# A change to a kernel

A Trainium2 kernel in raw Bass. Each change is traced through the code before it is run; then its result is given, and at the end why.

## The inputs

From the reference program:

~~~python
D_MODEL = 1024
BATCH = 1
SEQ = 512
DEPTH = 1
CHUNK = 64
QBLK = 128
N_MIXERS = 4
N_MEM = 256
ATT_HEADS = 16
ATT_HD = D_MODEL // ATT_HEADS
ML_HEADS = 4
ML_DK = D_MODEL // 2 // ML_HEADS
ML_DV = D_MODEL // ML_HEADS
GLA_HEADS = 4
GLA_DK = D_MODEL // 2 // GLA_HEADS
GLA_DV = D_MODEL // GLA_HEADS
GLA_RANK = 16
GLA_TAU = 16.0
XA_HEADS = 4
XA_HD = D_MODEL // XA_HEADS
D_FF = 2816
CONV_W = 3
DN_ALPHA = (2.0 * DEPTH) ** 0.25
DN_BETA = (8.0 * DEPTH) ** -0.25
LN_EPS = 1e-5
RMS_EPS = 1e-6
FOX_F_BIAS = 2.0
ML_F_BIAS = 3.0
SB_IN = 3 * D_MODEL
FOX_IN = 3 * D_MODEL + ATT_HEADS
ML_WIDTHS = [ML_HEADS * ML_DK, ML_HEADS * ML_DK, ML_HEADS * ML_DV, ML_HEADS * ML_DV, ML_HEADS, ML_HEADS]
GLA_WIDTHS = [GLA_HEADS * GLA_DK, GLA_HEADS * GLA_DK, GLA_HEADS * GLA_DV, GLA_HEADS * GLA_DV, GLA_RANK]
F32 = jnp.float32
HEAD_A = 64
N_HEADS_A = 8
C_A = N_HEADS_A * HEAD_A
R_DECAY = 64
R_ICLR = 64
R_VRES = 32
GN_EPS = HEAD_A * 1e-5
C_B = 512
C_C = 512
N_POOL_GROUPS = 4
def setup_inputs(seed=0):
    out = dict(first_inputs(seed))
    for name, value in second_inputs(seed + 1).items():
        if name != "x":
            out[name + "_2"] = value
    return out
def setup_inputs(seed=0):
    import zlib
    import numpy as np
    out = dict(_drawn_inputs(seed))
    spreads = {}
    factors = {'ffn_conv_b': 4.148,
     'rwkv_w_up_2': 28.766,
     'rwkv_a0_2': 4.333,
     'rwkv_k_k_2': 13.595,
     'rwkv_gn_b_2': 7.606,
     'rwkv_k_a_2': 2.693}
    for name, (base, spread) in spreads.items():
        noise = np.random.default_rng([zlib.crc32(name.encode()), seed]).standard_normal(out[name].shape)
        drawn = base * np.exp(spread * noise) if base else spread * noise
        out[name] = __import__('jax').numpy.asarray(drawn.astype(out[name].dtype))
    for name, factor in factors.items():
        out[name] = (out[name] * factor).astype(out[name].dtype)
    return out
~~~

## The kernel

This version passes the check below. Parts that the changes do not touch are left out, as marked.

~~~python
import numpy as np
from contextlib import ExitStack
import concourse.bass as bass
from concourse import mybir
F32 = mybir.dt.float32
F32R = mybir.dt.float32r
ALU = mybir.AluOpType
ACT = mybir.ActivationFunctionType
P = 128
SEQ = 512
MEM = 256
D = 1024
KB = D // P
# ... lines 14 to 16 left out
D_FF = 2816
FFB = D_FF // P
# ... lines 19 to 28 left out
UNIT = 8 * P
# ... lines 30 to 32 left out
U0, _u = {}, 0
for _name, _n in STAGE_UNITS:
    U0[_name] = _u
    _u += _n
UNITS = _u
UNITS_OF = dict(STAGE_UNITS)
DOWN_UNITS = 3
RING = 4
AHEAD = 3
EXTRA = tuple(U0["up"] + n for n in range(4)) + (U0["rwkv"] + 4, U0["rwkv"] + 5)
EXTRA_PLACES = 4
XA_KEYS = [1 + 4 * h + 2 * max(h - 1, 0) for h in range(XA_HEADS)]
# ... lines 45 to 51 stand in the diff
MV_UNITS = [[5, 7, 9, 11], [13, 14, 15, 16]]
FIRST_Q, FIRST_K = 12, 17
# ... lines 54 to 72 left out
LEVELS = [1, 2, 4, 8, 16, 32]
NL = len(LEVELS) - 1
HB = 64
CONST_WIDTHS = [("ident", P), ("mean", P), ("heads", P), ("strict", P),
                ("levels", (len(LEVELS) + 1) * HB), ("scan", SEQ)]
C0, _c = {}, 0
for _name, _n in CONST_WIDTHS:
    C0[_name] = _c
    _c += _n
CONST = _c
POOL_WINDOWS = (2, 4, 8, 16)
REGION = {0: (0, 512), 3: (512, 128), 1: (640, 384), 2: (1024, 256)}
SCORES = 1280
QUERIES = {3: (0, 512), 2: (512, 384), 0: (896, 128), 1: (1024, 256)}
QB = KB // 2
HS = SEQ // 2
PE_TILES, POOL_TILES, DVE_TILES = (1, 3, 5), (0, 2, 4), (6, 7)
OUT_PLACE = PE_TILES + POOL_TILES + DVE_TILES
def build_block(nc, w, xT, memT, vec, const, small, pool_count, outT):
    ctx = ExitStack()
    with ctx:
        def sem(name):
            return ctx.enter_context(nc.semaphore(name))
        def at(name, shape, kb, dt=F32):
            assert -2 * RING <= kb and BASE + int(kb * 1024) + 4 * int(np.prod(shape[1:])) <= nc.sbuf_usable_end, name
            return nc.alloc_sbuf_tensor_at(name, shape, dt, offset=BASE + int(kb * 1024))
        BASE = SCRATCH + 128 + 2 * RING * 1024
        w_lo = at("w_lo", [P, RING, UNIT], -2 * RING, F32R)
        stage = at("stage", [P, RING, UNIT], -2 * RING)
        w_hi = at("w_hi", [P, RING, UNIT], 2 * RING, F32R)
        H = at("H", [P, KB, SEQ], 32)
        x_hi = at("x_hi", [P, KB, SEQ], 48, F32R)
        x_lo = at("x_lo", [P, KB, SEQ], 64, F32R)
        Y = at("Y", [P, KB, SEQ], 80)
        con = at("con", [P, C0["levels"]], 96)
# ... lines 108 to 115 left out
        A0 = 115.5
# ... lines 117 to 147 left out
        soft_sum = at("soft_sum", [P, XA_HEADS, NS], A0 + 80.25)
        f_hi = at("f_hi", [P, FFB, SEQ], A0, F32R)
# ... lines 150 to 155 stand in the diff
        gcol = at("gcol", [P, 5, KB], A0 + 96)
        gmean = at("gmean", [P, 3], A0 + 96.25)
# ... lines 158 to 164 left out
        levels = at("levels", [P, len(LEVELS) + 1, HB], 26)
        scan_keep = at("scan_keep", [P, SEQ], 29.5)
# ... lines 167 to 220 left out
        s_hi = [at(f"s_hi{n}", [P, UNIT // 2], kb, F32R) for n, kb in enumerate(S_AT)]
        s_lo = [at(f"s_lo{n}", [P, UNIT // 2], kb + 2, F32R) for n, kb in enumerate(S_AT)]
        s_val = [at(f"s_val{n}", [P, UNIT // 2], kb + 2) for n, kb in enumerate(S_AT)]
        gates = at("gates", [P, 4, SEQ], A0 + 80)
        bt = at("bt", [P, 4, SEQ], 105.5)
# ... lines 226 to 231 stand in the diff
            return 4 + 2 * (j % 2) + part
        def SIG_MADE(part, j):
            return 4 * (j // 2) + 2 * part + j % 2 + 1
# ... lines 235 to 242 left out
        def V(name, j=0):
            return vcol[:, bass.ds(V0[name] + j, 1)]
        ident = C("ident")
# ... lines 246 to 260 left out
        UP_HALVES = 4
# ... lines 262 to 265 left out
        HALF = [slice(0, SEQ // 2), slice(SEQ // 2, SEQ)]
# ... lines 267 to 272 left out
        landed = [sem(f"landed{j}") for j in range(RING)]
# ... lines 274 to 278 left out
        whi_made = sem("whi_made")
        wlo_made = sem("wlo_made")
        unit_done = sem("unit_done")
        evac = sem("evac")
# ... lines 283 to 288 left out
        EV0 = {}
# ... lines 290 to 294 left out
        CREDIT = 2
# ... lines 296 to 306 left out
        BEFORE = {s: {n: sum(list(c.values())[:k]) for k, n in enumerate(c)} for s, c in EACH.items()}
# ... lines 308 to 320 left out
        h_made = sem("h_made")
# ... lines 322 to 344 left out
        ff_conv = sem("ff_conv")
        ff_tap = sem("ff_tap")
        ff_sig = sem("ff_sig")
# ... lines 348 to 353 stand in the diff
        rw_shifted_s = sem("rw_shifted")
# ... lines 355 to 367 left out
        levels_in_s = sem("levels_in")
# ... lines 369 to 421 left out
        t_made_s = sem("t_made")
        t_hi_s = sem("t_hi")
        t_lo_s = sem("t_lo")
        st_sum_s = sem("st_sum")
        st_hi_s = sem("st_hi")
        st_lo_s = sem("st_lo")
        st_done_s = sem("st_done")
        st_copy_s = sem("st_copy")
# ... lines 430 to 499 left out
        def _(pe):
            pe.sem_inc(unit_done, CREDIT)
            def product(out, u, slot, hi, lo, ready=None, blocks=8, k0=0, last_k=None, done=True, between=None):
                pe.wait_ge(wlo_made, 2 * u + 1)
                for k in range(blocks):
                    if k == 4:
                        pe.wait_ge(wlo_made, 2 * u + 2)
                    if between is not None and k in between:
                        between[k]()
                    if ready is not None:
                        pe.wait_ge(*ready(k))
                    if slot is None:
                        wh, wl = unit_hi(u)[:, k * P:(k + 1) * P], unit_lo(u)[:, k * P:(k + 1) * P]
                    else:
                        wh, wl = w_hi[:, slot, k * P:(k + 1) * P], w_lo[:, slot, k * P:(k + 1) * P]
                    first = k0 + k == 0
                    end = k0 + k == (blocks - 1 if last_k is None else last_k)
                    pe.matmul(out, wl, hi(k), start=first, stop=False)
                    pe.matmul(out, wh, lo(k), start=False, stop=False)
                    mm = pe.matmul(out, wh, hi(k), start=False, stop=end)
                if done:
                    mm.then_inc(unit_done, 1)
# ... lines 522 to 777 left out
            def xo_half(t, half, between):
                u, o = U0["xo"] + t, ps[:, XO_BANK[half][t], HALF[half]]
                for k in range(KB):
# ... lines 781 to 784 left out
                    wh, wl = unit_hi(u)[:, k * P:(k + 1) * P], unit_lo(u)[:, k * P:(k + 1) * P]
# ... lines 786 to 794 left out
                tile("xo", t, o_rows, o_rows_lo)
# ... lines 796 to 800 left out
            def halves(u0, banks, key, half, order, ahead):
# ... lines 802 to 811 left out
                for at_n, (n, k) in enumerate(order):
# ... lines 813 to 815 left out
                    if first_n[n] == at_n and not half:
                        pe.wait_ge(wlo_made, 2 * u + 1)
                    if k == 4 and not half:
                        pe.wait_ge(wlo_made, 2 * u + 2)
# ... lines 820 to 831 left out
            pe.wait_ge(evac, EV0["up"] + CREDIT)
            halves(U0["up"], range(UP_BANKS), "xo", 0, UP_FIRST,
                   {UP_FIRST.index((2, 0)): xo_y_read(9),
                    UP_FIRST.index((3, 0)): xo_y_read(10),
                    UP_FIRST.index((0, 5)): lambda: xo_sums(1, [0]),
                    UP_FIRST.index((0, 6)): lambda: xo_sums(1, [1])})
# ... lines 838 to 851 stand in the diff
                            lambda k: f_hi[:, 8 * c + k, :], lambda k: f_lo[:, 8 * c + k, :],
                            (lambda k: (ff_made, 8 * c + k + 3)) if first else None,
                            blocks=min(8, FFB - 8 * c), k0=8 * c, last_k=FFB - 1,
                            between=between if c == DOWN_UNITS - 1 else None)
            pe.wait_ge(ff_conv, UP_BANKS + 2 * FFB - 3)
            down_tile(0, U0["down"], 0, first=True)
            pe.wait_ge(ff_conv, UP_BANKS + 2 * FFB)
            pe.wait_ge(evac, EV0["down"] + CREDIT)
# ... lines 860 to 867 left out
            def joint_early():
                for at_n, src in ((MU, acc), (VAR, acc2), (GB, acc5), (GY, acc4), (ROOT2, acc3)):
                    pe.matmul(joint_place(1, at_n), C("mean"), src[:, HALF[1]], start=at_n in (MU, GB, GY), stop=False,
                              skip_group_check=True)
            def joint_late(src, table):
                for at_n, m in table:
                    pe.matmul(joint_place(1, at_n), m, src, start=False, stop=True, skip_group_check=True).then_inc(sums_done, 1)
# ... lines 875 to 880 left out
            def down_half(half):
                for c in range(DOWN_UNITS):
                    u = U0["down"] + DOWN_UNITS * (KB - 1) + c
                    for k in range(min(8, FFB - 8 * c)):
# ... lines 885 to 889 left out
                        wh, wl = unit_hi(u)[:, k * P:(k + 1) * P], unit_lo(u)[:, k * P:(k + 1) * P]
# ... lines 891 to 1159 left out
            def conv_blocks(j, k0, k1):
# ... lines 1161 to 1163 left out
                for k in range(k0, k1):
                    if k in (0, 4):
                        pe.wait_ge(wlo_made, 2 * u + 1 + k // 4)
                    wh, wl = w_hi[:, u % RING, k * P:(k + 1) * P], w_lo[:, u % RING, k * P:(k + 1) * P]
# ... lines 1168 to 1216 left out
            for j in range(CA):
                for c in range(2):
                    b = U0["pool"] + 2 * j + c
                    pe.wait_ge(evac, EV0["pool"] + 2 * j + c + CREDIT - 1)
# ... lines 1221 to 1230 left out
            def x_quarter(r, c):
                return lambda k: x_hi[:, QB * r + k, HALF[c]], lambda k: x_lo[:, QB * r + k, HALF[c]]
            def t_quarter(n):
                return lambda k: t_hi[n][:, k, :], lambda k: t_lo[n][:, k, :]
            def gate_pair(p, b, i=0, first=False):
                left, right = (slice(0, UNIT // 2), slice(UNIT // 2, UNIT))
                hi0, lo0, hi1, lo1 = (t[:, (b + d) % RING, :] for d in range(2) for t in (w_hi, w_lo))
# ... lines 1238 to 1244 stand in the diff
                pe.wait_ge(wlo_made, 24 * i + (2 * b + 2))
# ... lines 1246 to 1266 stand in the diff
                    pe.wait_ge(evac, EV0["branch"] + d + CREDIT - 1)
                    product(ps[:, b % 2 if d == 0 else 1 - b % 2, :], b + d, (b + d) % RING, x_rows, x_rows_lo)
                    if d == 0:
                        mix(CA - 1)
            def step(n, m, b, i=0, opening=None):
# ... lines 1272 to 1278 left out
                pe.wait_ge(wlo_made, 24 * i + 2 * (b + 3))
                slot = (b + 2) % RING
                for d in range(2):
                    for k in range(4):
                        kk = 4 * d + k
                        wh, wl = w_hi[:, slot, kk * P:(kk + 1) * P], w_lo[:, slot, kk * P:(kk + 1) * P]
                        hi, lo = ys_hi[:, CA * n + k, :], ys_lo[:, CA * n + k, :]
# ... lines 1286 to 1301 left out
        def _(act):
            act.preload_act_table_set("sigmoid_and_others")
            act.sem_inc(evac, CREDIT)
            def split_hi(b, i=0, step=0, parts=range(2)):
                if b in EXTRA:
                    act.wait_ge(extra_in[EXTRA.index(b) % EXTRA_PLACES], 16 * (EXTRA.index(b) // EXTRA_PLACES + 1))
                else:
                    beside = len([u for u in EXTRA if u < b and u % RING == b % RING])
                    act.wait_ge(landed[b % RING], 16 * (step // RING) * i + 16 * (b // RING + 1 - beside))
                for part in parts:
                    cols = slice(part * UNIT // 2, (part + 1) * UNIT // 2)
                    act.activation(unit_hi(b)[:, cols], unit_stage(b)[:, cols], ACT.Copy).then_inc(whi_made, 1)
# ... lines 1314 to 1341 left out
            def take_mem(u, bank, at=MEM):
                act.wait_ge(unit_done, u + CREDIT + 1)
                act.activation(mem_k[:, MK_UNITS.index(u), :], ps[:, bank, at:at + MEM], ACT.Copy).then_inc(evac, 1)
# ... lines 1345 to 1374 left out
                act.activation(o_hi[:, g, :], ps[:, bank, :], ACT.Copy).then_inc(sb_ohi, 1)
# ... lines 1376 to 1383 stand in the diff
                act.activation(norm_tile(n, "sqv")[:, p, :], Y[:, k, :], ACT.Square).then_inc(sq_made, 1)
# ... lines 1385 to 1401 left out
            def scale_shift(n):
                v = KB * NORMS[n]
                with act.Fori(0, KB) as k:
                    act.wait_ge(normed, k + 1 + BEFORE["normed"][n])
                    shift = V("ln_b", v + k)
                    act.activation(x_hi[:, k, :], Y[:, k, :], ACT.Identity, bias=shift).then_inc(xhi_made, 1)
                    act.activation(H[:, k, :], Y[:, k, :], ACT.Identity, bias=shift).then_inc(h_made, 1)
# ... lines 1409 to 1459 left out
            def xo_shift(half, k):
                cols, shift = HALF[half], V("ln_b", KB * NORMS["xo"] + k)
                act.wait_ge(normed, KB * half + k + 1 + BEFORE["normed"]["xo"])
                act.activation(x_hi[:, k, cols], Y[:, k, cols], ACT.Identity, bias=shift).then_inc(xhi_made, 1)
                act.activation(H[:, k, cols], Y[:, k, cols], ACT.Identity, bias=shift).then_inc(h_made, 1)
# ... lines 1465 to 1482 left out
            for k in range(KB):
# ... lines 1484 to 1521 stand in the diff
                if k >= 2:
# ... lines 1523 to 1541 left out
            def h_made_of(half, k):
                act.wait_ge(normed, KB * half + k + 1 + BEFORE["normed"]["down"])
                act.activation(H[:, k, HALF[half]], Y[:, k, HALF[half]], ACT.Identity,
                               bias=V("ln_b", KB * NORMS["down"] + k)).then_inc(h_made, 1)
            def x_hi_of(half, k):
                act.wait_ge(x_scaled, KB * half + k + 1)
                act.activation(x_hi[:, k, HALF[half]], Y[:, k, HALF[half]], ACT.Copy).then_inc(xhi_made, 1)
# ... lines 1549 to 1761 left out
            for j in range(CA):
                act.activation(rw_L[:, j, :], rw_L[:, j, :], ACT.Identity, bias=V("gn_b", j)).then_inc(gn_act_s, 1)
# ... lines 1764 to 1775 left out
            for j in range(4, 16):
# ... lines 1777 to 1785 left out
                if j == 8:
# ... lines 1787 to 1793 stand in the diff
            act.wait_ge(cv_lo_s, CA - 1)
# ... lines 1795 to 1815 left out
            def pair_hi(u, part):
                slot, cols = u % RING, slice(part * UNIT // 2, (part + 1) * UNIT // 2)
# ... lines 1818 to 1828 stand in the diff
                g = gates[:, 2 * (m % 2) + d, :]
# ... lines 1830 to 1845 left out
                third_hi(b + 4, 1)
# ... lines 1847 to 1859 stand in the diff
                    split_hi(b + 4)
# ... lines 1861 to 1918 left out
        def _(pool):
            def split_lo(b, i=0, step=0, parts=range(2)):
                for part in parts:
                    cols = slice(part * UNIT // 2, (part + 1) * UNIT // 2)
                    pool.wait_ge(whi_made, 2 * step * i + (2 * b + part + 1))
                    pool.tensor_tensor(unit_lo(b)[:, cols], unit_stage(b)[:, cols], unit_hi(b)[:, cols].bitcast(F32),
                                       ALU.subtract).then_inc(wlo_made, 1)
# ... lines 1926 to 1932 left out
            def split_x(n):
                with pool.Fori(0, KB) as k:
                    pool.wait_ge(h_made, k + 1 + BEFORE["h_made"][n])
# ... lines 1936 to 1944 left out
            def up_x_lo(half, k):
                pool.wait_ge(h_made, KB * half + k + 1 + BEFORE["h_made"]["xo"])
                pool.wait_ge(xhi_made, KB * half + k + 1 + BEFORE["xhi_made"]["xo"])
                pool.tensor_tensor(x_lo[:, k, HALF[half]], H[:, k, HALF[half]], x_hi[:, k, HALF[half]].bitcast(F32),
                                   ALU.subtract).then_inc(x_ready, 1)
            for half in range(2):
                for k in range(KB):
# ... lines 1952 to 1974 stand in the diff
                pool.tensor_tensor(x_lo[:, k, HALF[half]], Y[:, k, HALF[half]], x_hi[:, k, HALF[half]].bitcast(F32),
# ... lines 1976 to 2069 left out
            for j in range(CA):
                for c in range(2):
                    split_lo(U0["pool"] + 2 * j + c + AHEAD)
                    if j and c == 0:
                        pool_lo(j - 1)
            def pair_lo(p, n):
                u, part, after = ((0, 0, 3), (1, 1, 1), (0, 1, 4), (1, 0, 2))[n]
# ... lines 2077 to 2083 stand in the diff
                for n in range(4):
                    pair_lo(p, n)
            for p in range(2 * QB):
# ... lines 2087 to 2110 left out
            for half in range(2):
                for n, k in enumerate(POOL_TILES):
                    pool.wait_ge(fin0_s, KB // 2 * half + k // 2 + 1)
                    pool.tensor_tensor(outs[:, half, 3 + n, :], H[:, k, HALF[half]], Y[:, k, HALF[half]], ALU.add).then_inc(fin_p, 1)
        @block.vector
        def _(dve):
# ... lines 2117 to 2367 left out
            for k in range(KB):
                xo_scale(1, k)
                if k + 3 < KB:
# ... lines 2371 to 2390 stand in the diff
            link(dve.tensor_tensor(gcol[:, 0, :], lng, lng, ALU.mult))
            link(dve.scalar_tensor_tensor(out=gcol[:, 1, :], in0=lng, scalar=-2.0, in1=lnb, op0=ALU.mult, op1=ALU.mult))
# ... lines 2393 to 2601 left out
            def conv_out(t):
                B, Cc, Uu = (cb[:, t % 2, n, :] for n in range(3))
                tap = lambda n: V("conv_w", n * CA + t)
# ... lines 2605 to 2639 left out
            def whole(n, r, c):
                link(dve.tensor_tensor(t_val[n][:], x_hi[:, QB * r:QB * r + QB, HALF[c]].bitcast(F32),
                                       x_lo[:, QB * r:QB * r + QB, HALF[c]].bitcast(F32), ALU.add))
            def t_sums():
                whole(3, 0, 0)
# ... lines 2645 to 2659 stand in the diff
            conv_out(2)
            t_lows()
# ... lines 2662 to 2664 left out
            dve.sem_inc(st_sum_s, 4)
            dve.sem_inc(st_hi_s, 3)
            dve.sem_inc(st_lo_s, 3)
            dve.sem_inc(st_done_s, 4)
            dve.sem_inc(st_copy_s, 3)
            def pool_out(j):
                B = cb[:, j % 2, :, :]
                dve.wait_ge(pl_mm_s, j + 1)
                dve.wait_ge(evac, EV0["pool"] + 2 * j + 2 + CREDIT)
# ... lines 2674 to 2676 left out
            for j in range(CA):
                src = cb[:, j % 2, 0, :]
                dve.wait_ge(evac, EV0["pool"] + 2 * j + 1 + CREDIT)
# ... lines 2680 to 2691 left out
            def pair_sums(p):
                u = U0["branch"] + 3 * p
                A11, A12, A21, A22 = (stage[:, (u + d) % RING, h * UNIT // 2:(h + 1) * UNIT // 2] for d in range(2) for h in range(2))
# ... lines 2695 to 2716 stand in the diff
                g1 = gates[:, 2 * (p % 2) + 1, :].rearrange("p (h n) -> p h n", n=HS)
                dve.wait_ge(unit_done, U0["branch"] + 3 * p + 2 + CREDIT)
                dve.tensor_tensor(g1, g1, quarter[:, 4:5, :].to_broadcast([P, 2, HS]), ALU.add).then_inc(st_out_s, 1)
            pool_out(CA - 1)
            def taken(p):
# ... lines 2722 to 2726 left out
                for d in range(2):
                    g = 2 * (m % 2) + d
                    dve.wait_ge(evac, EV0["branch"] + 2 * p + d + 1 + CREDIT)
# ... lines 2730 to 2767 left out
def lay_out(i):
# ... lines 2769 to 2776 left out
    up = in_tiles(f(i["ffn_up"])[0])
    up = np.stack([up[:FFB], up[FFB:]], 1).reshape(2 * FFB, P, UNIT)
# ... lines 2779 to 2790 left out
    first = np.zeros((UNITS_OF["sb"], P, UNIT), np.float32)
# ... lines 2792 to 2794 left out
    first[V_UNITS], first[MV_UNITS] = values, mem_values
# ... lines 2796 to 2809 left out
    const = np.concatenate([
        np.eye(P, dtype=f32), np.full((P, P), 1.0 / D, f32), (r // HD_A == c // HD_A).astype(f32),
        (r < c).astype(f32),
        *[((r % HB // b % 2 == 0) & (c[:, :HB] // b == r % HB // b + 1)).astype(f32) for b in LEVELS],
        (r % HB == c[:, :HB]).astype(f32),
        np.broadcast_to((t % CH != 0).astype(f32), (P, SEQ))], 1)
# ... lines 2816 to 2833 left out
~~~

## The check

Each version is built for the chip and then run in the instruction-level simulator with its race detector on. The run must end, and the outputs must be finite and agree with the reference within bounds. A version can fail by a data race, a semaphore race, a deadlock, NaN or inf, wrong values, a read of memory that it has not written, or a refusal by the build. The simulator fills memory that was never written with NaN and refuses most reads of bytes that still belong to an earlier tile. The race detector takes semaphore waits and drains, with what follows from them, as order. Queue order serves between TensorE's matmuls and transposes, except in the row-tile case below; on another engine it does not order a compute instruction's write after an earlier compute instruction's read, whatever the distance. It also counts as data races, when nothing orders them, two engines on one PSUM bank and 32-partition quadrant, reads included; two matmuls from different row tiles of one tiling mode into one bank and quadrant; and two Pool instructions in which different Q7 cores both read or both write the same 16 partitions, the cores being counted from each operand's start partition. A wait on an engine's compute instruction covers its earlier compute instructions. Most reads of SBUF or PSUM bytes last written under another tensor's name are refused, padding included.

## Change 1, to the kernel above

~~~diff
--- before.py
+++ after.py
@@ -45,7 +45,7 @@
 XA_VALUES = [2 + 4 * min(h + 2, XA_HEADS) + 2 * h for h in range(XA_HEADS)]
 LAG = 4
 UP_BANKS = 4
-UP_TURN = UP_BANKS * AHEAD
+UP_SEVENTHS = tuple(range(5, 20, 2))
 WIDE = KB // 2
 GROUPS = D // SEQ
 V_UNITS = [[0, 1, 2, 3], [4, 6, 8, 10]]
@@ -150,6 +150,14 @@
         f_lo = at("f_lo", [P, FFB, SEQ], A0 + 44, F32R)
         conv = at("conv", [P, 4, SEQ], 88)
         gate_t = at("gate_t", [P, 2, SEQ], 105.5)
+        UT_AT = ((24, 28), (80, 84), (A0 + 88, A0 + 92), (A0 + 40, A0 + 84))
+        ut_hi = [at(f"ut_hi{n}", [P, QB, HS], hi, F32R) for n, (hi, lo) in enumerate(UT_AT)]
+        ut_lo = [at(f"ut_lo{n}", [P, QB, HS], lo, F32R) for n, (hi, lo) in enumerate(UT_AT)]
+        ut_val = [at(f"ut_val{n}", [P, QB, HS], lo) for n, (hi, lo) in enumerate(UT_AT)]
+        US_AT = ((101.5, 103.5), (109.5, 111.5), (A0 + 96, 113.5))
+        us_hi = [at(f"us_hi{n}", [P, UNIT // 2], hi, F32R) for n, (hi, lo) in enumerate(US_AT)]
+        us_lo = [at(f"us_lo{n}", [P, UNIT // 2], lo, F32R) for n, (hi, lo) in enumerate(US_AT)]
+        us_val = [at(f"us_val{n}", [P, UNIT // 2], lo) for n, (hi, lo) in enumerate(US_AT)]
         acc3 = at("acc3", [P, SEQ], A0 + 90)
         acc4 = at("acc4", [P, SEQ], A0 + 92)
         acc5 = at("acc5", [P, SEQ], A0 + 94)
@@ -226,6 +234,17 @@
         outs = at("outs", [P, 2, KB, SEQ // 2], 48)
         ps = ctx.enter_context(nc.psum_tensor("ps", [P, 8, 512], F32))
         quarter = ps[:].rearrange("p b (q n) -> p (b q) n", n=HS)
+        UX0, UX1, UY0, UY1, UE = 9, 10, 13, 14, 15
+        SEVENTHS = len(UP_SEVENTHS)
+        flat = ps[:].rearrange("p b n -> p (b n)")
+        def up_bank(t):
+            p = t // 2
+            return 2 * (p // 2 % 2) + t % 2 if p >= UP_SEVENTHS[0] and p % 2 == 0 else t % UP_BANKS
+        def up_row(t):
+            if t // 2 in UP_SEVENTHS:
+                first = (UX0, UY0)[t % 2] * HS
+                return flat[:, first:first + SEQ]
+            return ps[:, up_bank(t), :]
         def s_place(n, p):
             return (0, 1 + p % 2, 3)[n]
         def LORA_BANK(part, j):
@@ -348,6 +367,7 @@
         ff_f = sem("ff_f")
         ff_hi = sem("ff_hi")
         ff_made = sem("ff_made")
+        us_add = sem("us_add")
         rw_cols_s = sem("rw_cols")
         rw_f_s = sem("rw_f")
         rw_kk_s = sem("rw_kk")
@@ -838,14 +858,50 @@
             halves(U0["up"], range(UP_BANKS), "xo", 1, UP_SECOND, {})
             for l in range(UP_HALVES, UP_BANKS):
                 product(ps[:, l, :], U0["up"] + l, (U0["up"] + l) % RING, x_rows, x_rows_lo)
-            def up_product(t, i=0):
-                pe.wait_ge(ff_conv, UP_TURN * i + (t + 1))
-                product(ps[:, t % UP_BANKS, :], UP_TURN * i + (U0["up"] + t), (U0["up"] + t) % RING, x_rows, x_rows_lo)
-            with pe.Fori(0, (2 * FFB - UP_BANKS) // UP_TURN) as i:
-                for t in range(UP_BANKS, UP_BANKS + UP_TURN):
-                    up_product(t, i)
-            for t in range(UP_BANKS + (2 * FFB - UP_BANKS) // UP_TURN * UP_TURN, 2 * FFB):
-                up_product(t)
+            def up_product(t):
+                pe.wait_ge(ff_conv, t + 1)
+                product(ps[:, up_bank(t), :], U0["up"] + t, (U0["up"] + t) % RING, x_rows, x_rows_lo)
+            def up_seventh(n, wh, wl, hi, lo, start=False):
+                out = quarter[:, n, :]
+                for k in range(QB):
+                    cols = slice(k * P, (k + 1) * P)
+                    pe.matmul(out, wl[:, cols], hi[:, k, :], start=start and k == 0, stop=False, skip_group_check=True)
+                    pe.matmul(out, wh[:, cols], lo[:, k, :], start=False, stop=False, skip_group_check=True)
+                    mm = pe.matmul(out, wh[:, cols], hi[:, k, :], start=False, stop=(k == QB - 1), skip_group_check=True)
+                return mm
+            def up_pair(p):
+                n, b = UP_SEVENTHS.index(p), U0["up"] + 2 * p
+                left, right = slice(0, UNIT // 2), slice(UNIT // 2, UNIT)
+                hi0, lo0, hi1, lo1 = (t[:, (b + d) % RING, :] for d in range(2) for t in (w_hi, w_lo))
+                B11, B21, B22 = ([t[:, QB * r:QB * r + QB, HALF[c]] for t in (x_hi, x_lo)] for r, c in ((0, 0), (1, 0), (1, 1)))
+                T1, T2, T3, T4 = ([ut_hi[j][:], ut_lo[j][:]] for j in range(4))
+                pe.wait_ge(ff_conv, UP_BANKS + 2 * p - 2)
+                pe.wait_ge(wlo_made, 2 * b + 1)
+                up_seventh(UX0, hi0[:, left], lo0[:, left], *B11, start=True).then_inc(st_done_s, 1)
+                if n == 0:
+                    pe.wait_ge(t_lo_s, 4)
+                pe.wait_ge(st_lo_s, 3 * n + 1)
+                up_seventh(UE, us_hi[0][:], us_lo[0][:], *T1, start=True).then_inc(st_done_s, 1)
+                pe.wait_ge(st_lo_s, 3 * n + 2)
+                pe.wait_ge(st_copy_s, 4 * n + 1)
+                up_seventh(UX1, us_hi[1][:], us_lo[1][:], *T2).then_inc(st_done_s, 1)
+                pe.wait_ge(wlo_made, 2 * b + 2)
+                up_seventh(UX0, hi0[:, right], lo0[:, right], *B21)
+                pe.wait_ge(wlo_made, 2 * b + 4)
+                pe.wait_ge(st_copy_s, 4 * n + 3)
+                up_seventh(UY0, hi1[:, left], lo1[:, left], *T3).then_inc(st_done_s, 1)
+                pe.wait_ge(st_lo_s, 3 * n + 3)
+                up_seventh(UX1, us_hi[2][:], us_lo[2][:], *B22).then_inc(unit_done, 1)
+                pe.wait_ge(st_copy_s, 4 * n + 4)
+                up_seventh(UY0, hi1[:, right], lo1[:, right], *T4).then_inc(unit_done, 1)
+            for n in (UX1, UY0):
+                pe.matmul(quarter[:, n, :], ident, con[:, 0:HS], start=True, stop=True)
+            for p in range(UP_HALVES // 2, FFB):
+                if p in UP_SEVENTHS:
+                    up_pair(p)
+                else:
+                    for t in (2 * p, 2 * p + 1):
+                        up_product(t)
             def down_tile(t, u, bank, first=False, between=None):
                 for c in range(DOWN_UNITS):
                     product(ps[:, bank, :], u + c, (u + c) % RING,
@@ -1238,7 +1294,7 @@
                 A, Dq, Cq, B = (quarter[:, n, :] for n in (1, 2, 3, 4))
                 if first:
                     pe.wait_ge(pl_out_s, CA - 1)
-                    pe.wait_ge(t_lo_s, 4)
+                    pe.wait_ge(t_lo_s, 4 + 4)
                 pe.wait_ge(st_out_s, 8 * i + (2 * p + 2))
                 pe.wait_ge(wlo_made, 24 * i + (2 * b + 1))
                 seventh(B, hi0[:, left], lo0[:, left], *x_quarter(0, 0), start=True).then_inc(st_done_s, 1)
@@ -1246,21 +1302,21 @@
                 if first:
                     pe.wait_ge(evac, EV0["branch"] + 2 + CREDIT)
                 seventh(Dq, hi1[:, right], lo1[:, right], *t_quarter(3), start=True)
-                pe.wait_ge(st_lo_s, 12 * i + (3 * p + 1))
+                pe.wait_ge(st_lo_s, 3 * SEVENTHS + 12 * i + (3 * p + 1))
                 n = s_place(0, p)
                 seventh(Cq, s_hi[n], s_lo[n], *t_quarter(0)).then_inc(st_done_s, 1)
                 pe.wait_ge(wlo_made, 24 * i + (2 * b + 3))
                 seventh(A, hi0[:, right], lo0[:, right], *x_quarter(1, 0), start=True).then_inc(unit_done, 1)
-                pe.wait_ge(st_lo_s, 12 * i + (3 * p + 2))
-                pe.wait_ge(st_copy_s, 12 * i + (3 * p + 1))
+                pe.wait_ge(st_lo_s, 3 * SEVENTHS + 12 * i + (3 * p + 2))
+                pe.wait_ge(st_copy_s, 4 * SEVENTHS + 12 * i + (3 * p + 1))
                 n = s_place(1, p)
                 seventh(B, s_hi[n], s_lo[n], *t_quarter(1)).then_inc(st_done_s, 1)
-                pe.wait_ge(st_lo_s, 12 * i + (3 * p + 3))
-                pe.wait_ge(st_copy_s, 12 * i + (3 * p + 2))
+                pe.wait_ge(st_lo_s, 3 * SEVENTHS + 12 * i + (3 * p + 3))
+                pe.wait_ge(st_copy_s, 4 * SEVENTHS + 12 * i + (3 * p + 2))
                 n = s_place(2, p)
                 seventh(Cq, s_hi[n], s_lo[n], *x_quarter(1, 1)).then_inc(st_done_s, 1)
                 pe.wait_ge(wlo_made, 24 * i + (2 * b + 4))
-                pe.wait_ge(st_copy_s, 12 * i + (3 * p + 3))
+                pe.wait_ge(st_copy_s, 4 * SEVENTHS + 12 * i + (3 * p + 3))
                 seventh(B, hi1[:, left], lo1[:, left], *t_quarter(2)).then_inc(unit_done, 1)
             def gate_units(b):
                 for d in range(2):
@@ -1376,8 +1432,6 @@
             for g in range(PAIRS):
                 pair(g)
             act.preload_act_table_set("natural_log_exp_and_others")
-            act.dma_start(levels[:], const[:, C0["levels"]:C0["scan"]].rearrange("p (l n) -> p l n", n=HB)).then_inc(levels_in_s, 16)
-            act.dma_start(scan_keep[:], const[:, C0["scan"]:CONST]).then_inc(levels_in_s, 16)
             def square_of(n, k, p):
                 act.wait_ge(y_made, k + (1 + CREDIT + BEFORE["y_made"][n]))
                 act.wait_ge(acc2_made, max(k - 1, 0) + BEFORE["acc2_made"][n])
@@ -1484,38 +1538,96 @@
                 xo_shift(1, k)
             split_hi(U0["up"] + 4)
             act.preload_act_table_set("gelu_apprx_tanh_and_others")
-            def ff_taken(t, i=0):
-                p = UP_TURN // 2 * i + t // 2
+            def ff_taken(t):
+                p = t // 2
                 act.wait_ge(ff_made, p + 1)
-                act.wait_ge(unit_done, UP_TURN * i + (U0["up"] + t + CREDIT + 1))
-                act.activation(conv[:, t % UP_BANKS, :], ps[:, t % UP_BANKS, :], ACT.Identity,
+                if p in UP_SEVENTHS:
+                    act.wait_ge(us_add, 2 * UP_SEVENTHS.index(p) + 2)
+                act.wait_ge(unit_done, U0["up"] + t + CREDIT + 1)
+                act.activation(conv[:, t % UP_BANKS, :], up_row(t), ACT.Identity,
                                scale=V("ffn_conv", (4 + t % 2) * FFB + p),
                                bias=V("ffn_conv_b", (t % 2) * FFB + p)).then_inc(evac, 1)
-            def ff_gelu(t, i=0):
-                l = t % UP_BANKS
-                act.wait_ge(ff_conv, UP_TURN * i + (t + UP_BANKS))
+            def ff_gelu(p):
+                l = (2 * p + 1) % UP_BANKS
+                act.wait_ge(ff_conv, UP_BANKS + 2 * p + 1)
                 act.activation(gate_t[:, l // 2, :], conv[:, l - 1, :], ACT.Gelu_apprx_tanh).then_inc(ff_sig, 1)
-            def ff_top(t, i=0):
-                p = UP_TURN // 2 * i + t // 2
+            def ff_top(p):
                 act.wait_ge(ff_f, p + 3)
-                act.activation(f_hi[:, p, :], conv[:, t % UP_BANKS, :], ACT.Copy).then_inc(ff_hi, 1)
-            def ff_unit(t, i=0):
+                act.activation(f_hi[:, p, :], conv[:, 2 * p % UP_BANKS, :], ACT.Copy).then_inc(ff_hi, 1)
+            def ff_unit(t):
                 if t > 2:
-                    split_hi(U0["up"] + t + 2, i, UP_TURN)
-                ff_taken(t, i)
+                    split_hi(U0["up"] + t + 2)
+                ff_taken(t)
                 if t % 2:
-                    ff_gelu(t, i)
+                    ff_gelu(t // 2)
                 elif t:
-                    ff_top(t - 2, i)
-            for t in range(UP_BANKS):
+                    ff_top(t // 2 - 1)
+            def up_half_hi(t, part):
+                b = U0["up"] + t
+                cols = slice(part * UNIT // 2, (part + 1) * UNIT // 2)
+                beside = len([u for u in EXTRA if u < b and u % RING == b % RING])
+                act.wait_ge(landed[b % RING], 16 * (b // RING + 1 - beside))
+                act.activation(w_hi[:, b % RING, cols], stage[:, b % RING, cols], ACT.Copy).then_inc(whi_made, 1)
+            def up_sum_hi(p, n):
+                act.wait_ge(st_sum_s, 4 * UP_SEVENTHS.index(p) + (1, 3, 4)[n])
+                act.activation(us_hi[n][:], us_val[n][:], ACT.Copy).then_inc(st_hi_s, 1)
+            def up_copy(p, n):
+                i = UP_SEVENTHS.index(p)
+                to, of = ((UX1, UX0), (None, UE), (UY0, UX1), (UY1, UY0))[n]
+                if n == 1:
+                    act.wait_ge(ff_made, p + 1)
+                act.wait_ge(st_done_s, 4 * i + n + 1)
+                act.activation(conv[:, 2 * p % UP_BANKS, 0:HS] if n == 1 else quarter[:, to, :], quarter[:, of, :],
+                               ACT.Copy).then_inc(st_copy_s, 1)
+            def up_t_hi(n):
+                act.wait_ge(t_made_s, n + 1)
+                act.activation(ut_hi[n][:], ut_val[n][:], ACT.Copy).then_inc(t_hi_s, 1)
+            def beside_plain(p):
+                if p - 1 in UP_SEVENTHS:
+                    ff_taken(2 * p - 2)
+                    ff_taken(2 * p - 1)
+                up_half_hi(2 * p + 2, 0)
+                up_half_hi(2 * p + 2, 1)
+                up_half_hi(2 * p + 3, 1)
+                if p - 1 in UP_SEVENTHS:
+                    ff_gelu(p - 1)
+                up_sum_hi(p + 1, 0)
+                up_sum_hi(p + 1, 1)
+                act.wait_ge(st_sum_s, 4 * UP_SEVENTHS.index(p + 1) + 2)
+                up_half_hi(2 * p + 3, 0)
+                up_sum_hi(p + 1, 2)
+                ff_taken(2 * p)
+                ff_top(p - 1)
+            def beside_sevenths(p):
+                ff_taken(2 * p - 1)
+                up_half_hi(2 * p + 2, 0)
+                up_copy(p, 0)
+                up_half_hi(2 * p + 2, 1)
+                up_copy(p, 1)
+                ff_gelu(p - 1)
+                up_copy(p, 2)
+                up_half_hi(2 * p + 3, 0)
+                ff_top(p - 1)
+                up_copy(p, 3)
+                up_half_hi(2 * p + 3, 1)
+            for t in range(2 * UP_SEVENTHS[0] - 2):
                 ff_unit(t)
-            with act.Fori(0, (2 * FFB - UP_BANKS) // UP_TURN) as i:
-                for t in range(UP_BANKS, UP_BANKS + UP_TURN):
-                    ff_unit(t, i)
-            for t in range(UP_BANKS + (2 * FFB - UP_BANKS) // UP_TURN * UP_TURN, 2 * FFB):
+                if t in (5, 6):
+                    up_t_hi(2 * (t - 5))
+                    up_t_hi(2 * (t - 5) + 1)
+            for p in UP_SEVENTHS:
+                beside_plain(p - 1)
+                beside_sevenths(p)
+            last_p = UP_SEVENTHS[-1]
+            ff_taken(2 * last_p)
+            ff_taken(2 * last_p + 1)
+            ff_gelu(last_p)
+            for t in range(2 * last_p + 2, 2 * FFB):
                 ff_unit(t)
-            ff_top(2 * FFB - 2)
+            ff_top(FFB - 1)
             split_hi(U0["down"] + 2)
+            act.dma_start(levels[:], const[:, C0["levels"]:C0["scan"]].rearrange("p (l n) -> p l n", n=HB)).then_inc(levels_in_s, 16)
+            act.dma_start(scan_keep[:], const[:, C0["scan"]:CONST]).then_inc(levels_in_s, 16)
             act.preload_act_table_set("natural_log_exp_and_others")
             def down_square(k, cols, n):
                 act.wait_ge(y_made, n + 1 + CREDIT + BEFORE["y_made"]["down"])
@@ -1787,7 +1899,7 @@
                     act.dma_start(pool_n[:], pool_count).then_inc(pooln_in_s, 16)
                 if j == 13:
                     for n in range(4):
-                        act.wait_ge(t_made_s, n + 1)
+                        act.wait_ge(t_made_s, n + 5)
                         act.activation(t_hi[n][:], t_val[n][:], ACT.Copy).then_inc(t_hi_s, 1)
                 if c == 3:
                     conv_hi(t - 1)
@@ -1818,11 +1930,11 @@
                 act.wait_ge(landed[slot], 16 * (u // RING + 1 - len([v for v in EXTRA if v % RING == slot])))
                 act.activation(w_hi[:, slot, cols], stage[:, slot, cols], ACT.Copy).then_inc(whi_made, 1)
             def sum_hi(n, p):
-                act.wait_ge(st_sum_s, 4 * p + (1, 3, 4)[n])
+                act.wait_ge(st_sum_s, 4 * SEVENTHS + 4 * p + (1, 3, 4)[n])
                 at_n = s_place(n, p)
                 act.activation(s_hi[at_n][:], s_val[at_n][:], ACT.Copy).then_inc(st_hi_s, 1)
             def third_hi(u, p):
-                act.wait_ge(st_sum_s, 4 * p + 2)
+                act.wait_ge(st_sum_s, 4 * SEVENTHS + 4 * p + 2)
                 pair_hi(u, 0)
             def gate(m, p, d):
                 act.wait_ge(st_out_s, 2 * p + d + 3)
@@ -1847,13 +1959,13 @@
             def step(m, p):
                 b, g = U0["branch"] + 3 * p, 2 * (m % 2)
                 act.wait_ge(br_taken_s, 2 * p + 1)
-                act.wait_ge(st_done_s, 4 * p + 1)
+                act.wait_ge(st_done_s, 4 * SEVENTHS + 4 * p + 1)
                 act.activation(gates[:, g, 0:HS], quarter[:, 4, :], ACT.Copy).then_inc(st_copy_s, 1)
                 split_hi(b + 2)
                 act.wait_ge(br_taken_s, 2 * p + 2)
-                act.wait_ge(st_done_s, 4 * p + 2)
+                act.wait_ge(st_done_s, 4 * SEVENTHS + 4 * p + 2)
                 act.activation(gates[:, g + 1, :], ps[:, 1, :], ACT.Copy).then_inc(st_copy_s, 1)
-                act.wait_ge(st_done_s, 4 * p + 3)
+                act.wait_ge(st_done_s, 4 * SEVENTHS + 4 * p + 3)
                 act.activation(gates[:, g, HS:SEQ], quarter[:, 4, :], ACT.Copy).then_inc(st_copy_s, 1)
                 if p == 3 * QB - 1:
                     split_hi(b + 3)
@@ -1952,23 +2064,37 @@
                     up_x_lo(half, k)
             split_lo(U0["up"] + 4)
             pool.sem_inc(ff_made, 2)
-            def ff_low(p, slot):
+            def ff_low(p):
                 pool.wait_ge(ff_hi, p + 1)
-                pool.tensor_tensor(f_lo[:, p, :], conv[:, slot, :], f_hi[:, p, :].bitcast(F32),
+                pool.tensor_tensor(f_lo[:, p, :], conv[:, 2 * p % UP_BANKS, :], f_hi[:, p, :].bitcast(F32),
                                    ALU.subtract).then_inc(ff_made, 1)
-            def ff_unit(t, i=0):
+            def ff_unit(t):
                 if t and t % 2 == 0:
-                    ff_low(UP_TURN // 2 * i + t // 2 - 1, (t - 2) % UP_BANKS)
+                    ff_low(t // 2 - 1)
                 if t > 1:
-                    split_lo(U0["up"] + t + AHEAD, i, UP_TURN)
-            for t in range(UP_BANKS):
+                    split_lo(U0["up"] + t + AHEAD)
+            def up_pair_lo(p):
+                b = U0["up"] + 2 * p
+                for n, (d, part, after) in enumerate(((0, 0, 3), (0, 1, 4), (1, 1, 1), (1, 0, 2))):
+                    pool.wait_ge(st_sum_s, 4 * UP_SEVENTHS.index(p) + after)
+                    slot, cols = (b + d) % RING, slice(part * UNIT // 2, (part + 1) * UNIT // 2)
+                    pool.wait_ge(whi_made, 2 * b + n + 1)
+                    pool.tensor_tensor(w_lo[:, slot, cols], stage[:, slot, cols], w_hi[:, slot, cols].bitcast(F32),
+                                       ALU.subtract).then_inc(wlo_made, 1)
+            first_t = 2 * UP_SEVENTHS[0]
+            for t in range(first_t - 3):
                 ff_unit(t)
-            with pool.Fori(0, (2 * FFB - UP_BANKS) // UP_TURN) as i:
-                for t in range(UP_BANKS, UP_BANKS + UP_TURN):
-                    ff_unit(t, i)
-            for t in range(UP_BANKS + (2 * FFB - UP_BANKS) // UP_TURN * UP_TURN, 2 * FFB):
+            for p in UP_SEVENTHS:
+                up_pair_lo(p)
+                ff_low(p - 2)
+                split_lo(U0["up"] + 2 * p + 2)
+                ff_low(p - 1)
+                split_lo(U0["up"] + 2 * p + 3)
+            last_t = 2 * UP_SEVENTHS[-1] + 2
+            split_lo(U0["up"] + last_t + 2)
+            for t in range(last_t, 2 * FFB):
                 ff_unit(t)
-            ff_low(FFB - 1, (2 * FFB - 2) % UP_BANKS)
+            ff_low(FFB - 1)
             splits(U0["down"] + AHEAD, DOWN_UNITS * KB - AHEAD + 1)
             def x_lo_of(half, k):
                 pool.wait_ge(xhi_made, KB * half + k + 1 + BEFORE["xhi_made"]["pre"])
@@ -2077,7 +2203,7 @@
                 b = U0["branch"] + 3 * p
                 slot, cols = (b + u) % RING, slice(part * UNIT // 2, (part + 1) * UNIT // 2)
                 pool.wait_ge(whi_made, 2 * b + n + 1)
-                pool.wait_ge(st_sum_s, 4 * p + after)
+                pool.wait_ge(st_sum_s, 4 * SEVENTHS + 4 * p + after)
                 pool.tensor_tensor(w_lo[:, slot, cols], stage[:, slot, cols], w_hi[:, slot, cols].bitcast(F32),
                                    ALU.subtract).then_inc(wlo_made, 1)
             def pair_los(p):
@@ -2371,20 +2497,86 @@
                     xo_centre(1, k + 3)
             dve.sem_inc(ff_conv, UP_BANKS)
             dve.sem_inc(ff_f, 2)
-            with dve.Fori(0, FFB // 2) as i:
-                for j in range(UP_BANKS):
-                    p = 2 * i + j // 2
-                    tap = lambda c: V("ffn_conv", (2 * c + j % 2) * FFB + p)
-                    dve.wait_ge(evac, UP_BANKS * i + (EV0["up"] + j + CREDIT + 1))
-                    dve.scalar_tensor_tensor(out=conv[:, j, 1:SEQ], in0=ps[:, j, 0:SEQ - 1], scalar=tap(1),
-                                             in1=conv[:, j, 1:SEQ], op0=ALU.mult, op1=ALU.add).then_inc(ff_tap, 1)
-                    dve.wait_ge(ff_tap, UP_BANKS * i + (j + 1))
-                    dve.scalar_tensor_tensor(out=conv[:, j, 2:SEQ], in0=ps[:, j, 0:SEQ - 2], scalar=tap(0),
-                                             in1=conv[:, j, 2:SEQ], op0=ALU.mult, op1=ALU.add).then_inc(ff_conv, 1)
-                    if j % 2:
-                        dve.wait_ge(ff_conv, UP_BANKS * i + (j + 5))
-                        dve.wait_ge(ff_sig, p + 1)
-                        dve.tensor_tensor(conv[:, j - 1, :], conv[:, j, :], gate_t[:, j // 2, :], ALU.mult).then_inc(ff_f, 1)
+            def taps(t):
+                p, j, row = t // 2, t % UP_BANKS, up_row(t)
+                tap = lambda c: V("ffn_conv", (2 * c + t % 2) * FFB + p)
+                dve.wait_ge(evac, EV0["up"] + t + CREDIT + 1)
+                dve.scalar_tensor_tensor(out=conv[:, j, 1:SEQ], in0=row[:, 0:SEQ - 1], scalar=tap(1),
+                                         in1=conv[:, j, 1:SEQ], op0=ALU.mult, op1=ALU.add).then_inc(ff_tap, 1)
+                dve.wait_ge(ff_tap, t + 1)
+                dve.scalar_tensor_tensor(out=conv[:, j, 2:SEQ], in0=row[:, 0:SEQ - 2], scalar=tap(0),
+                                         in1=conv[:, j, 2:SEQ], op0=ALU.mult, op1=ALU.add).then_inc(ff_conv, 1)
+            def gated(p):
+                j = (2 * p + 1) % UP_BANKS
+                dve.wait_ge(ff_conv, UP_BANKS + 2 * p + 2)
+                dve.wait_ge(ff_sig, p + 1)
+                dve.tensor_tensor(conv[:, j - 1, :], conv[:, j, :], gate_t[:, j // 2, :], ALU.mult).then_inc(ff_f, 1)
+            def h_quarter(r, c):
+                return H[:, QB * r:QB * r + QB, HALF[c]]
+            def up_t(n):
+                if n == 0:
+                    dve.wait_ge(h_made, 2 * KB + BEFORE["h_made"]["xo"])
+                if n >= 2:
+                    dve.wait_ge(t_made_s, n - 1)
+                a, b = ((h_quarter(0, 1), h_quarter(0, 0)), (h_quarter(1, 1), ut_val[0][:]), (h_quarter(1, 1), h_quarter(0, 1)),
+                        (h_quarter(1, 0), ut_val[1][:]))[n]
+                if n == 1:
+                    dve.wait_ge(t_made_s, 1)
+                if n == 3:
+                    dve.wait_ge(t_made_s, 2)
+                dve.tensor_tensor(ut_val[n][:], a, b, ALU.subtract).then_inc(t_made_s, 1)
+            def up_t_low(n):
+                dve.wait_ge(t_hi_s, n + 1)
+                if n < 2:
+                    dve.wait_ge(t_made_s, 4)
+                dve.tensor_tensor(ut_lo[n][:], ut_val[n][:], ut_hi[n][:].bitcast(F32), ALU.subtract).then_inc(t_lo_s, 1)
+            def up_sums(p):
+                n, u = UP_SEVENTHS.index(p), U0["up"] + 2 * p
+                A11, A12, A21, A22 = (stage[:, (u + d) % RING, h * UNIT // 2:(h + 1) * UNIT // 2] for d in range(2) for h in range(2))
+                S1, S2, S4 = (us_val[j][:] for j in range(3))
+                dve.wait_ge(whi_made, 2 * u + 3)
+                if n:
+                    dve.wait_ge(unit_done, u - 2 + CREDIT)
+                dve.tensor_tensor(S1, A21, A22, ALU.add).then_inc(st_sum_s, 1)
+                dve.wait_ge(st_sum_s, 4 * n + 1)
+                dve.tensor_tensor(A21, A11, A21, ALU.subtract).then_inc(st_sum_s, 1)
+                dve.tensor_tensor(S2, S1, A11, ALU.subtract).then_inc(st_sum_s, 1)
+                dve.wait_ge(st_sum_s, 4 * n + 3)
+                dve.tensor_tensor(S4, A12, S2, ALU.subtract).then_inc(st_sum_s, 1)
+            def up_sum_low(p, j):
+                dve.wait_ge(st_hi_s, 3 * UP_SEVENTHS.index(p) + j + 1)
+                dve.tensor_tensor(us_lo[j][:], us_val[j][:], us_hi[j][:].bitcast(F32), ALU.subtract).then_inc(st_lo_s, 1)
+            def up_add(p):
+                n = UP_SEVENTHS.index(p)
+                extra = conv[:, 2 * p % UP_BANKS, 0:HS]
+                dve.wait_ge(st_copy_s, 4 * n + 4)
+                dve.wait_ge(unit_done, U0["up"] + 2 * p + CREDIT + 1)
+                for row in (UX1, UY1):
+                    dve.tensor_tensor(quarter[:, row, :], quarter[:, row, :], extra, ALU.add).then_inc(us_add, 1)
+            for p in range(FFB):
+                if p in UP_SEVENTHS:
+                    up_add(p)
+                taps(2 * p)
+                if p + 1 in UP_SEVENTHS:
+                    up_sum_low(p + 1, 2)
+                taps(2 * p + 1)
+                if p + 2 in UP_SEVENTHS:
+                    up_sums(p + 2)
+                gated(p)
+                if p == 1:
+                    up_t(0)
+                    up_t(1)
+                if p == 2:
+                    up_t(2)
+                    up_t(3)
+                    up_t_low(0)
+                    up_t_low(1)
+                if p + 2 in UP_SEVENTHS:
+                    up_sum_low(p + 2, 0)
+                    up_sum_low(p + 2, 1)
+                if p == 3:
+                    up_t_low(2)
+                    up_t_low(3)
             dve.wait_ge(ff_f, FFB + 2)
             lng = vcol[:, V0["ln_g"] + KB * NORMS["down"]:V0["ln_g"] + KB * (NORMS["down"] + 1)]
             lnb = vcol[:, V0["ln_b"] + KB * NORMS["down"]:V0["ln_b"] + KB * (NORMS["down"] + 1)]
@@ -2645,15 +2837,15 @@
                 whole(2, 0, 1)
                 whole(1, 1, 1)
                 dve.tensor_tensor(t_val[0][:], t_val[2][:], t_val[3][:], ALU.subtract).then_inc(t_made_s, 1)
-                dve.wait_ge(t_made_s, 1)
+                dve.wait_ge(t_made_s, 4 + 1)
                 whole(3, 1, 0)
                 link(dve.tensor_tensor(t_val[2][:], t_val[1][:], t_val[2][:], ALU.subtract))
                 dve.tensor_tensor(t_val[1][:], t_val[1][:], t_val[0][:], ALU.subtract).then_inc(t_made_s, 2)
-                dve.wait_ge(t_made_s, 3)
+                dve.wait_ge(t_made_s, 4 + 3)
                 dve.tensor_tensor(t_val[3][:], t_val[3][:], t_val[1][:], ALU.subtract).then_inc(t_made_s, 1)
             def t_lows():
                 for n in range(4):
-                    dve.wait_ge(t_hi_s, n + 1)
+                    dve.wait_ge(t_hi_s, n + 5)
                     dve.tensor_tensor(t_lo[n][:], t_val[n][:], t_hi[n][:].bitcast(F32), ALU.subtract).then_inc(t_lo_s, 1)
             conv_out(1)
             t_sums()
@@ -2695,22 +2887,22 @@
                 S1, S2, S4 = (s_val[s_place(n, p)][:] for n in range(3))
                 dve.wait_ge(whi_made, 2 * u + 2)
                 if p:
-                    dve.wait_ge(st_done_s, 4 * (p - 1) + 4)
+                    dve.wait_ge(st_done_s, 4 * SEVENTHS + 4 * (p - 1) + 4)
                 dve.tensor_tensor(S1, A21, A22, ALU.add).then_inc(st_sum_s, 1)
-                dve.wait_ge(st_sum_s, 4 * p + 1)
+                dve.wait_ge(st_sum_s, 4 * SEVENTHS + 4 * p + 1)
                 dve.tensor_tensor(A21, A11, A21, ALU.subtract).then_inc(st_sum_s, 1)
                 dve.tensor_tensor(S2, S1, A11, ALU.subtract).then_inc(st_sum_s, 1)
-                dve.wait_ge(st_sum_s, 4 * p + 3)
+                dve.wait_ge(st_sum_s, 4 * SEVENTHS + 4 * p + 3)
                 dve.tensor_tensor(S4, A12, S2, ALU.subtract).then_inc(st_sum_s, 1)
             def pair_sum_los(p):
                 for n in range(3):
                     at_n = s_place(n, p)
-                    dve.wait_ge(st_hi_s, 3 * p + n + 1)
+                    dve.wait_ge(st_hi_s, 3 * SEVENTHS + 3 * p + n + 1)
                     dve.tensor_tensor(s_lo[at_n][:], s_val[at_n][:], s_hi[at_n][:].bitcast(F32), ALU.subtract).then_inc(st_lo_s, 1)
             def gate_out(p):
                 g = 2 * (p % 2)
-                dve.wait_ge(st_done_s, 4 * p + 4)
-                dve.wait_ge(st_copy_s, 3 * p + 3)
+                dve.wait_ge(st_done_s, 4 * SEVENTHS + 4 * p + 4)
+                dve.wait_ge(st_copy_s, 4 * SEVENTHS + 3 * p + 3)
                 g0 = gates[:, g, :].rearrange("p (h n) -> p h n", n=HS)
                 dve.tensor_tensor(g0, g0, quarter[:, 1:4:2, :], ALU.add).then_inc(st_out_s, 1)
             def gate_out2(p):
~~~

### Trace

1. Hunks in diff order.
   - `UP_TURN` becomes `UP_SEVENTHS` = 5, 7, ..., 19 (8 pairs).
   - New SBUF names `ut_hi/lo/val` and `us_hi/lo/val`; `lo` and `val` of one index share an address.
   - PSUM quarters UX0=9, UX1=10, UY0=13, UY1=14, UE=15 (banks 4 to 7), with `up_bank` and `up_row`; new semaphore `us_add`.
   - PE: the `Fori` is unrolled, and `up_pair` does seven products.
   - Branch waits on `t_lo_s`, `st_lo_s`, `st_copy_s`, `st_done_s`, `st_sum_s`, `st_hi_s` and `t_made_s` are offset.
   - ACT: the `levels` and `scan_keep` loads move after the up stage; `beside_plain` and `beside_sevenths` are new.
   - Pool: `up_pair_lo`. DVE: `taps`, `gated`, `up_t`, `up_sums`, `up_sum_low`, `up_add`.

2. Algebra. T1=B12-B11, T2=B22-T1, T3=B22-B12, and the fourth is B21-T2, the negative of the usual T4. UX0 = P1 + A12·B21. UX1 = P1 + S2·T2 + S4·B22 + P5. UY0 = P1 + S2·T2 + S3·T3 + A22·(B21-T2). UY1 is the copy before the last product, plus P5. These are the four correct quarters. `up_row` starts at quarter 9 or 13 and runs 512 columns, so the two halves lie in order.

3. Do the matmuls without start add onto the copies that ACT writes? The Trainium skill (PSUM) says ScalarE writes change no written bits. `pe.matmul(quarter[:, n, :], ident, con[:, 0:HS], start=True, stop=True)` sets the bits in UX1 (bank 5) and UY0 (bank 6). The repeated starts go to UX0 (bank 4) and UE (bank 7), so the bits survive all eight pairs.

4. Bank conflicts. Copy 0 reads bank 4 while PE fills UE in bank 7; PE returns to UX1 and UX0 only after `st_copy_s, 4 * n + 1`. Copy 2 reads bank 5 and writes bank 6 while PE is in bank 4; `4 * n + 3` precedes UY0. Copy 3 reads 6 and writes 7 while PE is in 5. `up_add` touches 5 and 7 while PE finishes 6. The next pair waits `ff_conv, UP_BANKS + 2 * p - 2`: for p=7 that is 16, the taps of t=11. Closed.

5. Plain banks. p=4 uses 0,1; p=6 uses 2,3; p=8 uses 0,1; p=20 uses 0,1; p=21 uses 2,3. At t=42 the wait is 43, which covers t=38, past the last user of bank 2 (t=36). Closed.

6. Counts. Each pair gives `st_done_s` 4, `st_copy_s` 4, `st_sum_s` 4, `st_hi_s` 3 and `st_lo_s` 3; the offsets use these times SEVENTHS. `t_made_s`, `t_hi_s` and `t_lo_s` gain 4. ACT splits units through 9 in `ff_unit(7)`, 10 and 11 in `beside_plain(4)`, and 40 and 41 in `beside_sevenths(19)`; `ff_unit(40)` starts at 42. Pool ends with 42 before its last loop, and t=43 reaches 46. Both hand over without a gap.

7. Stage slots. `w_lo` aliases `stage`. Pool orders halves (0,0),(0,1),(1,1),(1,0), matching ACT, and waits for sums 3, 4, 1 and 2: after the last DVE access to A11, A12, A22 and A21 respectively. DVE begins after `whi_made, 2 * u + 3`, which follows both landings. `A21` is overwritten after `st_sum_s, 4 * n + 1`, so S1 has read it. Closed.

8. Memory reuse. `ut_hi3` lies over f_hi rows 20 and 21, which `ff_top(20)` and `ff_top(21)` write after gates 20 and 21, hence after pair 19's taps. `levels` is loaded after `ff_top(FFB - 1)`, past the last read of `ut_hi0` and `ut_lo0`. `gcol` is written after `ff_f, FFB + 2`. The end of `us_hi2`, A0+98, cannot be checked against the limit because `SCRATCH` is left out.

9. Deadlock at pair 5. DVE iteration 3 runs `up_sums(5)`, fed by ACT halves in `beside_plain(4)`, then `gated(3)`, whose gelu ACT already issued in `ff_unit(7)`. `up_sum_low(5, 2)` sits after `taps(8)`; ACT issues `up_sum_hi(5, 2)` before `ff_taken(8)`. A middle trip, p=7: `gated(5)` needs `ff_gelu(5)`, which precedes `up_sum_hi(7, 0)`. No cycle appears.

10. In-place lows. `us_lo[j]` overwrites `us_val[j]`. Which reads of `us_val` must finish first?
    - j=0: S2 reads S1. DVE then waits `st_sum_s, 4 * n + 3`, raised by S2 itself, so this is ordered before `up_sum_low(p, 0)`.
    - j=1: `dve.tensor_tensor(S4, A12, S2, ALU.subtract)` reads `us_val[1]` and raises `st_sum_s` to 4n+4. `up_sum_low(p, 1)` writes those bytes after only `st_hi_s, 3 * n + 2`.

11. Does that wait imply S4? For n=0, `st_hi_s` reaches 2 from `up_sum_hi(5, 1)`, which waited `st_sum_s >= 3`, raised by S2. ACT's only wait for 4 is in `up_sum_hi(5, 2)`, giving `st_hi_s` = 3, after this point in ACT's queue. So 2 can be met with S4 unfinished.

12. Does anything else between order it? `gated(3)` waits `ff_conv` 12, raised by `taps(7)` before `up_sums(5)`, and `ff_sig` 4, raised by ACT in `ff_unit(7)`. `up_sum_low(5, 0)` waits `st_hi_s` 1, behind `st_sum_s` 1. No wait there reaches an instruction at or after S4. Later pairs match: `ff_gelu(5)` also precedes `up_sum_hi(7, 0)`. Pool's `after` of 4 feeds `wlo_made`, on which DVE does not wait here.

13. Queue order on DVE does not count for a write after an earlier read under the stated check. The contrast is in the same hunk: `up_t_low` has `if n < 2: dve.wait_ge(t_made_s, 4)` for exactly this hazard, and `up_sum_low` has no counterpart. `pair_sum_los` has a similar shape, but the lines around its calls are left out, so it settles nothing.

14. Other in-place places. `up_t_low(0)` and `(1)` are guarded, and `ut_val[2]` and `[3]` have no other DVE reader. `up_add` overwrites UX1 after the products into UX1 of PE's pair, which waited for earlier taps through `ff_conv`. ACT rewrites the extra in `conv` after `us_add`. Closed.

15. Forecast: arithmetic, counts and banks hold. The fault met first is the unordered pair S4 reading `us_val[1]` and `up_sum_low(p, 1)` writing `us_lo[1]`, already at p=5. No printed wait joins them on any schedule, so a data race is expected. The remaining doubt is how the detector treats that DVE pair.

Verdict before the run: it fails with a data race (chance of passing: 30 in 100).

### Result

The version passed the check. It also gave the right result on a Trainium2 chip.

## Why change 1 passed

A near version failed with a data race:

~~~text
RaceCondition: Single-core race (core 0)
WRITE(conv_102) without proper synchronization with prior op READ(conv_102) which is DVE instruction #394, but this WRITE is only synchronized with DVE instructions through #393.
Prior Instruction I-13826 : DVE TensorTensor out=[dt.float32@ps_set+3584:[[4096, 128], [1, 256]]] in=[dt.float32@ps_set+3584:[[4096, 128], [1, 256]], dt.float32@conv_102_set+1024:[[2048, 128], [1, 256]]] op=AluOpType.add  update:S[us_add]++1
[cut]
~~~

From that version to this one:

~~~diff
--- before.py
+++ after.py
@@ -1543,5 +1543,5 @@
                 act.wait_ge(ff_made, p + 1)
                 if p in UP_SEVENTHS:
-                    act.wait_ge(us_add, 2 * UP_SEVENTHS.index(p) + 1 + t % 2)
+                    act.wait_ge(us_add, 2 * UP_SEVENTHS.index(p) + 2)
                 act.wait_ge(unit_done, U0["up"] + t + CREDIT + 1)
                 act.activation(conv[:, t % UP_BANKS, :], up_row(t), ACT.Identity,
~~~

`up_copy(p, 1)` parks the quarter from UE in `conv[:, 2 * p % UP_BANKS, 0:HS]`. In `up_add`, DVE reads that extra twice, for UX1 and UY1, and each add raises `us_add`. ACT's `ff_taken(2 * p)` then overwrites the same conv row. The line that keeps it right is `act.wait_ge(us_add, 2 * UP_SEVENTHS.index(p) + 2)`: 2 for p=5, 16 for p=19, always both adds.

The near version waited for `+ 1 + t % 2`, so for even t only the first add. Its message fits exactly. Output `ps_set+3584` is 14·256, quarter UY1, the second add. Input `conv_102_set+1024` is slot 2, which is 2p % 4 for every odd p. The write is ordered through DVE #393, likely the UX1 add, but not #394. Queue order on DVE lends ACT nothing here. The message and the check's wait rule decide the case.

UX1 and UY0 accumulate onto copies by ACT because an identity matmul set their written bits; the pairs' later starts go to banks 4 and 7, and those of the plain tiles to banks 0 to 3. That rests on the Trainium skill's PSUM page.

The trace in hindsight. Step 15, which rests on steps 10 to 13, went wrong as a forecast: "No printed wait joins them on any schedule, so a data race is expected." The recount still finds no explicit wait from S4 to `up_sum_low(p, 1)`, since `st_hi_s` 3n+2 follows only `st_sum_s` 4n+3. Yet the detector reported nothing, so treating a missing wait between these two DVE instructions as grounds to expect a report was unproved. The passing version has that pair. Why it is accepted is not shown. `pair_sum_los` uses the same wait shape in the kernel that already passed; step 13 set it aside, though it should have lowered the certainty.

Step 14 reached the decisive place but closed it with "after `us_add`", without a count. The two-row loop in `up_add` and the `+ 2` in `ff_taken` show that both reads are covered.

To carry over. When a buffer is borrowed as scratch and another engine later overwrites it, count every read of it and check that the overwriting engine waits for the last one, not the first.
